# A change to a kernel

A Trainium2 kernel in raw Bass. Each change is traced through the code before it is run; then its result is given, and at the end why.

## The inputs

From the reference program:

~~~python
D_MODEL = 1024
BATCH = 1
SEQ = 256
DEPTH = 1
CHUNK = 64
N_META = 16
Q_BLOCK = 128
ROPE_THETA = 10000.0
NORM_EPS = 1e-6
NEG_INF = -1e30
FOX_HEADS = 8
FOX_HEAD_DIM = 64
DSA_HEADS = 8
Q_RANK = 256
KV_RANK = 128
QK_NOPE_DIM = 64
QK_ROPE_DIM = 32
V_HEAD_DIM = 64
IDX_HEADS = 4
IDX_HEAD_DIM = 64
IDX_ROPE_DIM = 32
IDX_TOPK_MAX = 256
N_EXPERTS = 32
TOP_K = 4
D_EXPERT = D_MODEL
SWIGLU_ALPHA = 1.702
SWIGLU_LIMIT = 7.0
EXPERT_BLOCK = 128
FOX_WIDTH = FOX_HEADS * FOX_HEAD_DIM
DSA_WIDTH = DSA_HEADS * V_HEAD_DIM
IN_SPLITS = (FOX_WIDTH, FOX_WIDTH, FOX_WIDTH, FOX_HEADS, Q_RANK, KV_RANK, QK_ROPE_DIM, IDX_HEAD_DIM, IDX_HEADS, D_MODEL, D_MODEL)
D_IN = sum(IN_SPLITS)
kernel_name = 'hybrid_fox_dsa_moe_meta_layer'
_drawn_inputs = setup_inputs
def setup_inputs(seed: int = 0) -> dict:
    key = jax.random.key(seed)
    ks = jax.random.split(key, 24)
    f32 = jnp.float32
    L = DEPTH
    def nrm(k, shape, scale):
        return jax.random.normal(k, shape, f32) * scale
    def gain(k, shape):
        return 1.0 + 0.02 * jax.random.normal(k, shape, f32)
    return {
        'x': nrm(ks[0], (BATCH, SEQ, D_MODEL), 1.0),
        'meta_tokens': nrm(ks[1], (N_META, D_MODEL), 1.0),
        'norm_mix_g': gain(ks[2], (L, D_MODEL)),
        'w_in': nrm(ks[3], (L, D_MODEL, D_IN), D_MODEL ** -0.5),
        'b_forget': nrm(ks[4], (L, FOX_HEADS), 0.1),
        'q_norm_g': gain(ks[5], (L, Q_RANK)),
        'w_uq': nrm(ks[6], (L, Q_RANK, DSA_HEADS * (QK_NOPE_DIM + QK_ROPE_DIM)), Q_RANK ** -0.5),
        'kv_norm_g': gain(ks[7], (L, KV_RANK)),
        'w_uk': nrm(ks[8], (L, DSA_HEADS, QK_NOPE_DIM, KV_RANK), KV_RANK ** -0.5),
        'w_uv': nrm(ks[9], (L, DSA_HEADS, KV_RANK, V_HEAD_DIM), KV_RANK ** -0.5),
        'w_qidx': nrm(ks[10], (L, Q_RANK, IDX_HEADS * IDX_HEAD_DIM), Q_RANK ** -0.5),
        'kidx_ln_g': gain(ks[11], (L, IDX_HEAD_DIM)),
        'kidx_ln_b': nrm(ks[12], (L, IDX_HEAD_DIM), 0.02),
        'w_branch_a': nrm(ks[13], (L, FOX_WIDTH, D_MODEL), FOX_WIDTH ** -0.5),
        'w_branch_b': nrm(ks[14], (L, DSA_WIDTH, D_MODEL), DSA_WIDTH ** -0.5),
        'w_out': nrm(ks[15], (L, D_MODEL, D_MODEL), D_MODEL ** -0.5),
        'norm_ffn_g': gain(ks[16], (L, D_MODEL)),
        'w_router': nrm(ks[17], (L, D_MODEL, N_EXPERTS), D_MODEL ** -0.5),
        'b_router': nrm(ks[18], (L, N_EXPERTS), 0.01),
        'w_gate_up': nrm(ks[19], (L, N_EXPERTS, D_MODEL, 2 * D_EXPERT), D_MODEL ** -0.5),
        'b_gate_up': nrm(ks[20], (L, N_EXPERTS, 2 * D_EXPERT), 0.01),
        'w_down': nrm(ks[21], (L, N_EXPERTS, D_EXPERT, D_MODEL), D_EXPERT ** -0.5),
        'b_down': nrm(ks[22], (L, N_EXPERTS, D_MODEL), 0.01),
        'norm_final_g': gain(ks[23], (D_MODEL,)),
    }
def setup_inputs(seed=0):
    import zlib
    import numpy as np
    out = dict(_drawn_inputs(seed))
    spreads = {}
    factors = {'kv_norm_g': 3.241, 'b_gate_up': 8.0, 'b_down': 8.0, 'norm_final_g': 2.904}
    for name, (base, spread) in spreads.items():
        noise = np.random.default_rng([zlib.crc32(name.encode()), seed]).standard_normal(out[name].shape)
        drawn = base * np.exp(spread * noise) if base else spread * noise
        out[name] = jnp.asarray(drawn.astype(out[name].dtype))
    for name, factor in factors.items():
        out[name] = (out[name] * factor).astype(out[name].dtype)
    return out
~~~

## The kernel

This version passes the check below. Parts that the changes do not touch are left out, as marked.

~~~python
import concourse.bass as bass
from concourse import mybir
from contextlib import ExitStack
P = 128
D = 1024
SEQ = 256
META = 16
KEYS = META + SEQ
CH = D // P
HEADS = 8
HD = 64
NOPE, ROPE = 64, 32
QK = NOPE + ROPE
QRANK, KVRANK = 256, 128
IH, ID = 4, 64
TOPK_SEL = 64
EXPERTS, TOPK = 32, 4
ARENA = 31800
CAP = 64
PAIRS = EXPERTS // 2
RCOLS = EXPERTS + 2
# ... lines 22 to 26 left out
MID = 8 + QRANK + KVRANK + ROPE + ID + IH
C_GA = C_MID + MID
C_GB = C_GA + D
D_IN = C_GB + D
M_F, M_CQ, M_CKV, M_KR, M_KI, M_IW = 0, 8, 264, 392, 424, 488
TILES = [(P, META), (P, META + P), (META, 0)]
WIDTH = [META + P, META + 2 * P]
K_ID, K_LT, K_ONE, K_FM, K_CM, K_IOTA, K_COS, K_SIN = 0, 128, 256, 384, 656, 928, 992, 1040
K_THR = 1088
# ... lines 36 to 44 stand in the diff
LAST_READ = [("mid", 2)] * 2 + [("ka", 1), ("ka", 3), ("qa", 1), ("qa", 3)] + [("va", 2)] * 2 \
    + [("gate", 2 * m + 1) for m in range(8)] + [("ba", 3)] * 2 + [("bb", 3)] * 2 \
# ... lines 47 to 52 stand in the diff
    jobs += [("xT", 2, 0), ("mid", 2), "vec2"]
    jobs += [("ka", k) for k in range(4)]
# ... lines 55 to 82 left out
def build(nc, x, meta, w_in, b_forget, w_uq, w_uk, w_uv, w_qidx, kln_g, kln_b, w_a, w_b, w_out,
          norm_mix_g, norm_ffn_g, q_norm_g, kv_norm_g, w_router, b_router, w_gu, b_gu, w_dn, b_dn,
# ... lines 85 to 91 left out
    with ctx:
        def sb(name, cols, dt=f32):
            return ctx.enter_context(nc.sbuf_tensor(name, [P, cols], dt))
        def sem(name):
            return ctx.enter_context(nc.semaphore(name))
# ... lines 97 to 103 stand in the diff
        bfor = sb("bfor", HEADS)
        klng = sb("klng", ID)
        klnb = sb("klnb", ID)
        brt = sb("brt", EXPERTS)
        st = sb("st", 64)
        rk = sb("rk", 8 * EXPERTS)
        gates = sb("gates", 2 * RCOLS)
        rank = sb("rank", 2 * RCOLS)
        top8 = sb("top8", 16)
        npf = sb("npf", 4)
        npi = sb("npi", 1, i32)
        arena = sb("arena", ARENA)
        at = [0]
        def take(n):
            at[0] += n
            assert at[0] <= ARENA, at[0]
            return arena[:, at[0] - n:at[0]]
        xs = take(3 * D)
# ... lines 122 to 131 left out
        kk = take(3 * 96).rearrange("p (t n) -> p t n", t=3)
        sq = take(3 * 96)
        logf = take(4 * 24)
        gaS = take(CH * SEQ)
        gbS = take(CH * SEQ)
        oaT = take(4 * SEQ).rearrange("p (c k) -> p c k", c=4)
        obT = take(4 * SEQ).rearrange("p (c k) -> p c k", c=4)
        at[0] = tail = max(at[0], 15 * D)
        xnT = take(CH * KEYS).rearrange("p (c k) -> p c k", c=CH)
# ... lines 141 to 146 left out
        pr = take(3 * KEYS)
        sm = take(3 * KEYS)
# ... lines 149 to 156 stand in the diff
        rt = xs[:, 2048:2048 + 1024]
        gaS = gaS.rearrange("p (c k) -> p c k", c=CH)
        gbS = gbS.rearrange("p (c k) -> p c k", c=CH)
        qcat = qcat.rearrange("p (h k) -> p h k", h=HEADS)
        kcat = kcat.rearrange("p (h k) -> p h k", h=HEADS)
        isc = isc.rearrange("p (t k) -> p t k", t=2)
        wrk = wrk.rearrange("p (t k) -> p t k", t=2)
        selb = selb.rearrange("p (t k) -> p t k", t=2)
        pr = pr.rearrange("p (t k) -> p t k", t=3)
        sm = sm.rearrange("p (t k) -> p t k", t=3)
        rel = rel.rearrange("p (t k) -> p t k", t=3)
        pT = pT.rearrange("p (b t k) -> p b t k", b=4, t=3)
        logf = logf.rearrange("p (a n) -> p a n", a=4)
        at[0] = 0
        hs = take(2 * D).rearrange("p (t n) -> p t n", t=2)
        hT = take(CH * SEQ).rearrange("p (c k) -> p c k", c=CH)
        xg = take(CH * P).rearrange("p (c j) -> p c j", c=CH)
        braw = arena[0:EXPERTS, at[0]:at[0] + 2 * D]
        gl = take(2 * D).rearrange("p (e n) -> p e n", e=2)
# ... lines 176 to 179 left out
        yr = take(D)
# ... lines 181 to 183 left out
        gfin = take(D)
        bdn = take(D)[0:EXPERTS, :]
        which = take(P)[0:EXPERTS, :]
        fin = gl.rearrange("p e n -> p (e n)").rearrange("p (t n) -> p t n", t=2)
        assert at[0] <= tail
        ident = kst[:, K_ID:K_ID + P]
# ... lines 190 to 197 left out
        psum = ctx.enter_context(nc.psum_tensor("psum", [P, 8 * 512], f32))
        bank = [psum[:, n * 512:(n + 1) * 512] for n in range(8)]
        def banks(a, b):
            return psum[:, a * 512:b * 512]
        s_x = [sem(f"x_tile{t}_loaded") for t in range(3)]
        s_vec = sem("feature_vectors_loaded")
# ... lines 204 to 208 left out
        s_btf = sem("biases_transposed")
        s_bT = sem("biases_in_sbuf")
# ... lines 211 to 218 stand in the diff
        s_clear = sem("pool_cleared")
        s_ss = sem("x_squares_summed")
# ... lines 221 to 246 left out
        s_hs = sem("h_scaled")
        s_half = sem("first_half_of_projection_done")
# ... lines 249 to 258 left out
        s_gl = sem("gate_up_rows_in_sbuf")
# ... lines 260 to 281 left out
        def job_bank(name):
            return bank[JOB[name] % ROT]
# ... lines 284 to 287 left out
        def fill_end(last, name):
            last.then_inc(filled[JOB[name] % ROT], 1)
        def wait_filled(eng, name):
            eng.wait_ge(filled[JOB[name] % ROT], JOB[name] // ROT + 1)
        def empty_end(last, name):
            last.then_inc(emptied[JOB[name] % ROT], 1)
# ... lines 294 to 311 stand in the diff
                wait_filled(sp, LAST_READ[n - NSLOT])
            sp.dma_start(dst, src).then_inc(slot_loaded[n % NSLOT], 16)
        def in_cols(sp, n, col, width):
            load(sp, n, slot(n)[:, 0:CH * width].rearrange("p (c n) -> p c n", c=CH),
                 w_in_v[:, :, col:col + width])
        def in_rows(sp, n, w, row):
# ... lines 318 to 324 stand in the diff
            sp.dma_start(kst[:, 0:P], consts[:, 0:P]).then_inc(s_idn, 16)
            in_cols(sp, 0, C_MID, MID // 2)
            sp.dma_start(h1[:, D:2 * D], x[0, P:2 * P, :]).then_inc(s_x[1], 16)
            sp.dma_start(xs[0:META, 2 * D:3 * D], meta).then_inc(s_x[2], 16)
            in_cols(sp, 1, C_MID + MID // 2, MID // 2)
            for k in range(2):
                in_cols(sp, 2 + k, C_KA + 256 * k, 256)
            for k in range(2):
                in_cols(sp, 4 + k, C_QA + 256 * k, 256)
            for k in range(2):
                in_cols(sp, 6 + k, C_VA + 256 * k, 256)
            for k in range(4):
                in_cols(sp, 8 + k, C_GA + 256 * k, 256)
            for k in range(4):
                in_cols(sp, 12 + k, C_GB + 256 * k, 256)
            for k in range(2):
                in_rows(sp, 16 + k, w_a, 256 * k)
            for k in range(2):
                in_rows(sp, 18 + k, w_b, 256 * k)
            for k in range(4):
                in_rows(sp, 20 + k, w_out, 256 * k)
# ... lines 346 to 389 stand in the diff
            n_pass = sp.value_load(npi[0:1, 0:1], min_val=1, max_val=SEQ // CAP)
# ... lines 391 to 397 stand in the diff
                for n in range(2):
                    sp.wait_ge(s_fin, 2 * t + n + 1)
                    col = slice(n * 512, (n + 1) * 512)
                    sp.dma_start(out[0, t * P:(t + 1) * P, col], fin[:, t, col]).then_inc(s_out, 16)
            sp.wait_ge(s_out, 64)
        @block.gpsimd
        def _(pool):
            nc.gpsimd.memset(st[:], 1.0).then_inc(s_clear, 1)
            nc.gpsimd.memset(mid[:, 2, :], 0.0).then_inc(s_clear, 1)
            vector_rows(pool, q_norm_g, LATENT, 2, s_vec2)
            vector_rows(pool, kv_norm_g, LATENT + V_KV - V_Q, 1, s_vec2)
            for dst, src in ((bfor, b_forget), (klng, kln_g), (klnb, kln_b), (brt, b_router)):
                pool.dma_start(dst[:], src.broadcast_to([P, dst.shape[1]])).then_inc(s_late, 16)
            pool.dma_start(kst[:, P:KCOLS], consts[:, P:KCOLS]).then_inc(s_kst, 16)
            pool.dma_start(wuk.rearrange("p (k r) -> p k r", k=4),
                           w_uk[0].rearrange("(k a) n r -> (a n) k r", a=2)).then_inc(s_mixw, 16)
            pool.dma_start(wuv.rearrange("p (h v) -> p h v", h=HEADS),
# ... lines 415 to 422 stand in the diff
            nc.gpsimd.memset(qaT[HD:HD + 1, :, :], 1.0).then_inc(s_clear, 1)
            wait_emptied(pool, "FT")
            for h in range(HEADS):
                pool.dma_start(kaT[HD:HD + 1, h, :], nF[h:h + 1, :]).then_inc(s_nf, 16)
# ... lines 427 to 433 stand in the diff
                sc.wait_ge(s_x[t], 16)
                src = h1[:, t * D:(t + 1) * D] if t < 2 else xs[0:META, 2 * D:3 * D]
                sc.activation(qtok[0:rows, 0, :], src, ACT.Square, accum_out=st[0:rows, t:t + 1]).then_inc(s_ss, 1)
                sc.wait_ge(s_ms, t + 1)
                sc.activation(st[:, 3 + t:4 + t], st[:, 3 + t:4 + t], ACT.Sqrt).then_inc(s_sd, 1)
            def copy_out(name, dst, src):
                wait_filled(sc, name)
                empty_end(sc.activation(dst, src, ACT.Copy), name)
            def strips_out(name, dst, width):
                wait_filled(sc, name)
                for j in range(4):
                    ins = sc.activation(dst[0:META, 2, j * width:(j + 1) * width],
                                        job_bank(name)[32 * j:32 * j + META, 0:width], ACT.Copy)
                empty_end(ins, name)
# ... lines 448 to 455 left out
            sc.activation(e, e, ACT.Exp, scale=-1.0).then_inc(s_ach, 1)
# ... lines 457 to 488 left out
            for n in range(2 * IH):
# ... lines 490 to 494 left out
                ins = sc.activation(rel[:, n % 3, 0:WIDTH[t]], job_bank(name)[:, 0:WIDTH[t]], ACT.Relu,
                                    scale=IH ** -0.5 * ID ** -0.5)
# ... lines 497 to 506 left out
            def output_tile(n):
                sc.wait_ge(s_pv, 4 * n + 4)
                dst = (oaT if n < 2 else obT)[:, :, (n % 2) * P:(n % 2 + 1) * P]
                sc.activation(dst, bank[6 + n % 2].rearrange("p (c k) -> p c k", c=4), ACT.Copy).then_inc(s_on, 1)
            for i, (b, t, h) in enumerate(ITEMS):
# ... lines 512 to 515 left out
                sc.activation(pr[:, i % 3, 0:w], sm[:, i % 3, 0:w], ACT.Exp, scale=-1.0,
                              bias=st[:, 16 + i % 3:17 + i % 3],
                              accum_out=rk[:, i:i + 1]).then_inc(s_exp, 1)
                if i % 2 == 1:
                    name = ("gate", i // 2)
                    dst = (gaS if i < 16 else gbS)[:, i // 2 % CH, :]
                    wait_filled(sc, name)
                    empty_end(sc.activation(dst, job_bank(name)[:, 0:SEQ], ACT.Sigmoid), name)
# ... lines 524 to 526 left out
            sc.dma_start(braw, b_gu[0]).then_inc(s_bias, 16)
            sc.activation(st[:, 60:61], st[:, 61:62], ACT.Sqrt)
            for t in range(2):
                for n in range(2):
                    wait_emptied(sc, ("out", t, n))
                sc.activation(sg.rearrange("p e n -> p (e n)"), h1[:, t * D:(t + 1) * D], ACT.Square,
                              accum_out=st[:, 20 + t:21 + t]).then_inc(s_hss, 1)
# ... lines 534 to 541 stand in the diff
                sc.wait_ge(s_rmx, t + 1)
                sc.activation(rk[:, 64 + 32 * t:96 + 32 * t], rk[:, 32 * t:32 * t + 32], ACT.Exp,
                              bias=st[:, 24 + t:25 + t]).then_inc(s_rex, 1)
            sc.wait_ge(s_btf, 1)
            sc.activation(biasT[:], job_bank(("out", 1, 0)), ACT.Copy).then_inc(s_bT, 1)
            sc.wait_ge(s_np, 1)
            n_pass = sc.value_load(npi[0:1, 0:1], min_val=1, max_val=SEQ // CAP)
            with sc.Fori(0, n_pass) as b:
                with sc.Fori(0, TURNS) as j:
                    turn = sc.snap(b * TURNS + j)
                    for u in range(UNROLL):
                        g = turn * UNROLL + u
                        sc.wait_ge(s_pgf, g + 1)
# ... lines 555 to 561 stand in the diff
                        sc.activation(yr[:, 0:512], bank[2], ACT.Copy).then_inc(s_y, 1)
                        down_done(sc, turn, u)
                        sc.activation(yr[:, 512:D], bank[3], ACT.Copy).then_inc(s_y, 1)
            sc.activation(st[:, 60:61], st[:, 61:62], ACT.Sqrt)
            for t in range(2):
                sc.wait_ge(s_acc[t], n_pass * PAIRS)
                sc.activation(hs[:, t, :], h1[:, t * D:(t + 1) * D], ACT.Square,
# ... lines 569 to 572 left out
        def _(dve):
# ... lines 574 to 579 left out
            def scaled(dst, src, vec, cols):
# ... lines 581 to 589 left out
            def input_scale(t):
                rows = TILES[t][0]
                dve.wait_ge(s_ss, t + 1)
                v.tensor_scalar(st[:, 3 + t:4 + t], st[:, t:t + 1], 1.0 / D, EPS, ALU.mult, ALU.add).then_inc(s_ms, 1)
                dve.wait_ge(s_sd, t + 1)
                link(v.reciprocal(st[:, 3 + t:4 + t], st[:, 3 + t:4 + t]))
                src = h1[:, t * D:(t + 1) * D] if t < 2 else xs[0:META, 2 * D:3 * D]
                v.tensor_scalar(xs[0:rows, t * D:(t + 1) * D], src, st[0:rows, 3 + t:4 + t], None,
                                ALU.mult).then_inc(s_xs, 1)
            def input_features(t):
                rows, col = TILES[t]
                for n in range(2 if t < 2 else 1):
                    name = ("xT", t, n)
                    wait_filled(dve, name)
                    cs = 4 if t < 2 else CH
                    src = job_bank(name)[:, 0:cs * rows].rearrange("p (c k) -> p c k", c=cs)
                    empty_end(scaled(xnT[:, 4 * n:4 * n + cs, col:col + rows], src,
                                     vT[:, V_MIX + 4 * n:V_MIX + 4 * n + cs], [cs, rows]), name)
# ... lines 608 to 614 stand in the diff
                input_scale(t)
                input_features(t)
# ... lines 617 to 622 left out
            wait_filled(dve, "vec2")
            empty_end(v.tensor_copy(vT[:, V_Q:V_ROWS], job_bank("vec2")[:, 0:V_ROWS - V_Q]), "vec2")
            wait_emptied(dve, "vec2")
            ki = mid[:, :, M_KI:M_KI + ID]
            kc = kk[:, :, 0:ID]
# ... lines 628 to 656 left out
            for n, o in enumerate((0, ID)):
                last = rope4(kk[:, :, o:o + 16], kk[:, :, o + 16:o + 32], kk[:, :, o:o + 16],
                             kk[:, :, o + 16:o + 32], cos, sin, tmp3[4 * n:4 * n + 4])
            last.then_inc(s_kk, 1)
# ... lines 661 to 687 left out
            for n in range(2 * IH):
# ... lines 689 to 691 left out
                base = cmask[:, KEYS - w:KEYS] if h == 0 else isc[:, t, 0:w]
# ... lines 693 to 696 left out
            for t in range(2):
                w = WIDTH[t]
                for r in range(TOPK_SEL // 8):
                    src = isc[:, t, 0:w] if r == 0 else wrk[:, t, 0:w]
# ... lines 701 to 705 left out
            for i in range(len(ITEMS) + 2):
                if i < len(ITEMS):
# ... lines 708 to 710 left out
                    scale = (QK if b else HD) ** -0.5
# ... lines 712 to 714 left out
                    ins = v.tensor_tensor_reduce(out=sm[:, i % 3, 0:w], in0=job_bank(("S", i))[:, 0:w],
                                                 in1=mask, scale=-scale, scalar=3e38, op0=ALU.add,
                                                 op1=ALU.min, accum_out=st[:, 16 + i % 3:17 + i % 3])
# ... lines 718 to 725 left out
                if i >= 2:
# ... lines 727 to 731 left out
                    src = job_bank(("PT", k))
# ... lines 733 to 743 left out
            for m in range(4):
                name = ("bb", m)
                wait_filled(dve, name)
                for k in range(2):
                    wait_emptied(dve, ("gate", CH + 2 * m + k))
# ... lines 749 to 769 left out
            def gathered(n):
                for k in range(2):
                    dve.wait_ge(s_gath, n * 2 + (k + 1))
                    scaled(xg[:, 4 * k:4 * k + 4, :], bank[k].rearrange("p (c j) -> p c j", c=4),
                           vT[:, V_FFN + 4 * k:V_FFN + 4 * k + 4], [4, P]).then_inc(s_xg, 1)
            def add_rows(n):
                for t in range(2):
                    dve.wait_ge(s_sc, n * 2 + (t + 1))
                    half = h1[:, t * D:(t + 1) * D]
                    v.tensor_tensor(half, half, banks(4 + 2 * t, 6 + 2 * t), ALU.add).then_inc(s_acc[t], 1)
# ... lines 780 to 788 left out
            def features_out(t, n):
                name = ("hT", t, n)
                wait_filled(dve, name)
                src = job_bank(name).rearrange("p (c k) -> p c k", c=4)
# ... lines 793 to 853 left out
            with dve.Fori(0, n_pass) as b:
                with dve.Fori(0, TURNS) as j:
                    turn = dve.snap(b * TURNS + j)
# ... lines 857 to 862 left out
                    for u in range(UNROLL):
                        g = turn * UNROLL + u
                        pair = j * (2 * UNROLL) + 2 * u
# ... lines 866 to 870 left out
                        gate_pair(bass.ds(pair + 2, 2)).then_inc(s_pick, 1)
                        for e in range(2):
                            rows = banks(6, 8).rearrange("p (m j) -> p m j", m=8)
# ... lines 874 to 890 left out
                    assert step[0] == UNROLL * STEPS
                v.tensor_scalar(rank[:], rank[:], -float(CAP), None, ALU.add).then_inc(s_moe, 1)
                dve.wait_ge(s_moe, (b * TURNS + TURNS) * (UNROLL * STEPS) + (b + 1))
            dve.wait_ge(s_gfin, 16)
            dve.wait_ge(s_fss, 2)
            v.tensor_scalar(st[:, 30:32], st[:, 28:30], 1.0 / D, EPS, ALU.mult, ALU.add).then_inc(s_fms, 1)
            dve.wait_ge(s_fsd, 1)
            link(v.reciprocal(st[:, 30:32], st[:, 30:32]))
            for t in range(2):
                for n in range(2):
                    col = slice(n * 512, (n + 1) * 512)
                    v.scalar_tensor_tensor(fin[:, t, col], h1[:, t * D + n * 512:t * D + (n + 1) * 512],
# ... lines 903 to 905 left out
        def _(pe):
            mm = nc.tensor.matmul
            tr = nc.tensor.transpose
# ... lines 909 to 915 stand in the diff
            for _ in range(WARM_UP):
# ... lines 917 to 923 stand in the diff
                for n in range(2 if t < 2 else 1):
                    name = ("xT", t, n)
                    fill_begin(pe, name)
                    for c in range(4 if t < 2 else CH):
                        ins = tr(job_bank(name)[:, c * rows:(c + 1) * rows],
                                 xs[0:rows, t * D + (4 * n + c) * P:t * D + (4 * n + c + 1) * P],
                                 ident[0:rows, 0:rows])
                    fill_end(ins, name)
            half = MID // 2
            def mid_block(t, s):
                rows, col = TILES[t]
# ... lines 935 to 939 left out
                loaded(s)
                for c in range(CH):
                    ins = mm(job_bank(name)[:, s * half:(s + 1) * half], xnT[:, c, col:col + rows],
# ... lines 943 to 952 left out
            def meta_strips(name, width, weight):
                fill_begin(pe, name)
                chunks = CH if weight(0, 1) is not None else 1
# ... lines 956 to 960 left out
                fill_end(ins, name)
            q = MID // 4
            wait_emptied(pe, ("xT", 2, 0))
            meta_strips(("mid", 2), q, lambda j, c: win(j // 2, half)[:, c, (j % 2) * q:(j % 2 + 1) * q])
# ... lines 965 to 971 stand in the diff
                loaded(s)
                for c in range(CH):
                    ins = mm(job_bank(name)[:, 0:width], win(s)[:, c, k * P:(k + 1) * P],
                             xnT[:, c, cols:cols + width], start=c == 0, stop=c == CH - 1)
                fill_end(ins, name)
# ... lines 977 to 981 left out
            for c in range(2):
                for t in range(2):
                    ins = tr(job_bank(name)[:, c * SEQ + t * P:c * SEQ + (t + 1) * P],
                             mid[:, t, M_CQ + c * P:M_CQ + (c + 1) * P], ident)
            fill_end(ins, name)
# ... lines 987 to 1036 left out
            def fox_values(t):
                name = ("va", t)
                rows, col = TILES[t]
# ... lines 1040 to 1108 left out
            def values(j):
# ... lines 1110 to 1119 left out
                for k in list(range(t + 1)) + [2]:
                    rows = META if k == 2 else P
# ... lines 1122 to 1126 left out
            def branch_block(kind, m):
                b, src, s0 = (0, oaT, 16) if kind == "ba" else (1, obT, 18)
# ... lines 1129 to 1162 left out
            def project(t, n, c0, c1):
# ... lines 1164 to 1166 left out
                for c in range(c0, c1):
                    if t == 0 and n == 0 and c % 2 == 0:
                        pe.wait_ge(s_mg, c // 2 + 1)
                        loaded(20 + c // 2)
                    w = slot(20 + c // 2).rearrange("p (k n) -> p k n", k=2)[:, c % 2, :]
                    ins = mm(job_bank(name), gaS[:, c, t * P:(t + 1) * P], w[:, n * 512:(n + 1) * 512],
                             start=c == 0, stop=c == CH - 1)
                if c1 == CH:
                    fill_end(ins, name)
                return ins
            def residual_features(t, n):
                name = ("hT", t, n)
                fill_begin(pe, name)
# ... lines 1180 to 1186 stand in the diff
                wrv = wr[:].rearrange("p (c e) -> p c e", c=CH)
                for c in range(4 * n, 4 * n + 4):
                    ins = mm(bank[7 - t][:, 0:EXPERTS], hT[:, c, t * P:(t + 1) * P], wrv[:, c, :],
                             start=c == 0, stop=c == CH - 1)
                if n == 1:
                    ins.then_inc(s_rt, 1)
            def gather(k):
                for c in range(4):
                    for t in range(2):
                        ins = mm(bank[k][:, c * P:(c + 1) * P], hs[:, t, (4 * k + c) * P:(4 * k + c + 1) * P],
                                 pick[:, t, :], start=t == 0, stop=t == 1)
                ins.then_inc(s_gath, 1)
            def gather_first(t, k):
                for c in range(4):
                    ins = mm(bank[k][:, c * P:(c + 1) * P], hs[:, t, (4 * k + c) * P:(4 * k + c + 1) * P],
# ... lines 1202 to 1207 left out
            ins.then_inc(s_half, 1)
# ... lines 1209 to 1216 left out
            pe.wait_ge(s_wr, 16)
            route(0, 0)
            route(0, 1)
            residual_features(1, 0)
# ... lines 1221 to 1228 stand in the diff
            wait_emptied(pe, ("out", 1, 0))
            bias_features(0)
# ... lines 1231 to 1234 left out
            mm(rb[:, 96:160], ones, mk[0].unsqueeze(1).broadcast_to([P, 2, EXPERTS]), start=True,
# ... lines 1236 to 1239 left out
            pe.wait_ge(s_hs, 1)
# ... lines 1241 to 1250 left out
            pe.wait_ge(s_hs, 2)
# ... lines 1252 to 1256 left out
                wait_emptied(pe, last_jobs[n])
            def expert_pair(turn, u):
# ... lines 1259 to 1267 stand in the diff
                        ins = tr(bank[6 + m // 4][:, (m % 4) * P:(m % 4 + 1) * P],
                                 gl[:, e, m * P:(m + 1) * P], ident)
                    ins.then_inc(s_tf, 1)
                for e in range(2):
                    for c in range(CH):
                        if e == 0 and c % 4 == 0:
                            pe.wait_ge(s_xg, g * 2 + (c // 4 + 1))
                        if e == 0 and c == 2:
                            pe.wait_ge(s_pick, g + 1)
                            for t in range(2):
                                ins = tr(bank[0][:, t * P:(t + 1) * P], pickg[:, t, :], ident)
# ... lines 1279 to 1293 stand in the diff
                            for n in range(2):
                                for h in range(2):
# ... lines 1296 to 1301 left out
                features(1)
                gather(1)
# ... lines 1304 to 1318 stand in the diff
                for t in range(2):
# ... lines 1320 to 1326 left out
            with pe.Fori(0, n_pass) as b:
                with pe.Fori(0, TURNS) as j:
                    turn = pe.snap(b * TURNS + j)
                    for u in range(UNROLL):
                        expert_pair(turn, u)
_INS = ['x', 'meta_tokens', 'w_in', 'b_forget', 'w_uq', 'w_uk', 'w_uv', 'w_qidx', 'kidx_ln_g', 'kidx_ln_b',
        'w_branch_a', 'w_branch_b', 'w_out', 'norm_mix_g', 'norm_ffn_g', 'q_norm_g', 'kv_norm_g',
        'w_router', 'b_router', 'w_gate_up', 'b_gate_up', 'w_down', 'b_down', 'norm_final_g']
def _constants(np):
# ... lines 1336 to 1344 left out
    half = ROPE // 2
    inv = (np.float32(10000.0) ** (-np.arange(half, dtype=np.float32) / np.float32(half))).astype(np.float32)
    for t, (rows, col) in enumerate(TILES):
# ... lines 1348 to 1373 left out
~~~

## The check

Each version is built for the chip and then run in the instruction-level simulator with its race detector on. The run must end, and the outputs must be finite and agree with the reference within bounds. A version can fail by a data race, a semaphore race, a deadlock, NaN or inf, wrong values, a read of memory that it has not written, or a refusal by the build. The simulator fills memory that was never written with NaN and refuses most reads of bytes that still belong to an earlier tile.

## Change 1, to the kernel above

~~~diff
--- before.py
+++ after.py
@@ -36,9 +36,14 @@
 KCOLS = 1092
 SLOT = 2048
 NSLOT = 8
-ESLOT = 16
 MIX_LOADS = 24
-PAIR_LOADS = 24
+GU_ROWS = 2
+DN_ROWS = 2 * GU_ROWS
+EWIDTH = GU_ROWS * 2 * D
+ESLOT = 2 * NSLOT * SLOT // EWIDTH
+GU_LOADS = CH // GU_ROWS
+DN_LOADS = CH // DN_ROWS
+PAIR_LOADS = 2 * (GU_LOADS + DN_LOADS)
 UNROLL = 2
 TURNS = PAIRS // UNROLL
 USES = UNROLL * PAIR_LOADS // ESLOT
@@ -47,6 +52,7 @@
     + [None] * 2 + [("out", 1, 1)] * 2
 V_MIX, V_FFN, V_Q, V_KV, V_ROWS = 0, 8, 16, 18, 19
 LATENT = 32
+FFN_AT = 64
 def mixer_jobs():
     jobs = ["vec"]
     jobs += [("xT", 0, 0), ("xT", 0, 1), ("mid", 0), ("xT", 1, 0), ("xT", 1, 1), ("mid", 1)]
@@ -97,7 +103,7 @@
         ring = sb("ring", NSLOT * SLOT)
         kst = sb("kst", KCOLS)
         h1 = sb("h1", 2 * D)
-        vraw = sb("vraw", P)
+        vraw = sb("vraw", P * GU_ROWS)
         vT = sb("vT", V_ROWS)
         biasT = sb("biasT", 16 * EXPERTS)
         wr = sb("wr", CH * EXPERTS)
@@ -149,8 +155,8 @@
         selb = take(2 * KEYS)
         wrk = take(2 * KEYS)
         ukT = take(512)
-        assert at[0] - tail >= (ESLOT - NSLOT) * SLOT
-        more = arena[:, tail:tail + (ESLOT - NSLOT) * SLOT]
+        assert at[0] - tail >= NSLOT * SLOT
+        more = arena[:, tail:tail + NSLOT * SLOT]
         rel = oaT.rearrange("p c k -> p (c k)")[:, 0:3 * KEYS]
         wq = gaS.rearrange("p (c n) -> p c n", c=2)
         qtok = gbS.rearrange("p (t n) -> p t n", t=2)
@@ -211,8 +217,9 @@
         s_late = sem("late_vectors_loaded")
         s_wr = sem("router_loaded")
         s_gfin = sem("final_gain_loaded")
-        slot_loaded = [sem(f"slot{n}_loaded") for n in range(ESLOT)]
-        slot_used = [sem(f"slot{n}_used") for n in range(ESLOT)]
+        slot_loaded = [sem(f"slot{n}_loaded") for n in range(NSLOT)]
+        wide_loaded = [sem(f"wide_slot{n}_loaded") for n in range(ESLOT)]
+        wide_used = [sem(f"wide_slot{n}_used") for n in range(ESLOT)]
         last_half = [sem(f"last_chunk_of_expert{e}_loaded") for e in range(2)]
         filled = [sem(f"bank{n}_filled") for n in range(ROT)]
         emptied = [sem(f"bank{n}_emptied") for n in range(ROT)]
@@ -294,18 +301,18 @@
         def wait_emptied(eng, name):
             eng.wait_ge(emptied[JOB[name] % ROT], JOB[name] // ROT + 1)
         def gate_up_done(eng, turn, u, e):
-            k = PAIR_LOADS * u + 8 * e + 7
-            eng.wait_ge(slot_used[place(k)], turn * USES + (k // ESLOT + 1))
+            k = PAIR_LOADS * u + GU_LOADS * e + GU_LOADS - 1
+            eng.wait_ge(wide_used[k % ESLOT], turn * USES + (k // ESLOT + 1))
         def down_done(eng, turn, u):
             k = PAIR_LOADS * u + PAIR_LOADS - 1
-            eng.wait_ge(slot_used[place(k)], turn * USES + (k // ESLOT + 1))
+            eng.wait_ge(wide_used[k % ESLOT], turn * USES + (k // ESLOT + 1))
+        def strided(row, c, j):
+            return row.rearrange("q (b p j) -> q b j p", p=P, j=j)[:, c // j, c % j, :]
         def slot(n):
             return ring[:, (n % NSLOT) * SLOT:(n % NSLOT + 1) * SLOT]
-        def place(k):
-            return (k + NSLOT) % ESLOT
         def eslot(k):
-            n = place(k)
-            return ring[:, n * SLOT:(n + 1) * SLOT] if n < NSLOT else more[:, (n - NSLOT) * SLOT:(n - NSLOT + 1) * SLOT]
+            home, n = divmod(k % ESLOT, ESLOT // 2)
+            return (ring if home else more)[:, n * EWIDTH:(n + 1) * EWIDTH]
         w_in_v = w_in[0].rearrange("(c p) n -> p c n", p=P)
         def load(sp, n, dst, src):
             if n >= NSLOT:
@@ -318,7 +325,7 @@
             load(sp, n, slot(n).rearrange("p (k n) -> p k n", k=2),
                  w[0, row:row + 2 * P, :].rearrange("(k p) n -> p k n", p=P))
         def vector_rows(eng, dram, row, rows, loaded):
-            eng.dma_start(vraw[row:row + rows, :], dram.rearrange("a (c p) -> (a c) p", p=P)).then_inc(loaded, 16)
+            eng.dma_start(vraw[row:row + rows, 0:P], dram.rearrange("a (c p) -> (a c) p", p=P)).then_inc(loaded, 16)
         @block.sync
         def _(sp):
             sp.dma_start(h1[:, 0:D], x[0, 0:P, :]).then_inc(s_x[0], 16)
@@ -346,44 +353,50 @@
             def expert_load(j, kk):
                 u, k = divmod(kk, PAIR_LOADS)
                 pair = j * (2 * UNROLL) + 2 * u
-                if k < 16:
-                    src = w_gu[0, bass.ds(pair + k // 8, 1), (k % 8) * P:(k % 8 + 1) * P, :]
-                    sp.dma_start(eslot(kk), src.rearrange("e p n -> p (e n)")).then_inc(slot_loaded[place(kk)], 16)
-                elif k < PAIR_LOADS - 2:
-                    r = 2 * P * ((k - 16) // 2)
-                    src = w_dn[0, bass.ds(pair + k % 2, 1), r:r + 2 * P, :]
-                    sp.dma_start(eslot(kk).rearrange("p (k n) -> p k n", k=2),
-                                 src.rearrange("e (k p) n -> p (e k) n", p=P)).then_inc(slot_loaded[place(kk)], 16)
-                elif k == PAIR_LOADS - 2:
-                    for half in range(2):
-                        for e in range(2):
-                            r = (CH - 2 + half) * P
-                            sp.dma_start(eslot(kk + e)[:, half * D:(half + 1) * D],
-                                         w_dn[0, bass.ds(pair + e, 1), r:r + P, :].rearrange("e p n -> p (e n)")
-                                         ).then_inc(last_half[e] if half else slot_loaded[place(kk + e)], 16)
+                n = kk % ESLOT
+                if k < 2 * GU_LOADS:
+                    r = (k % GU_LOADS) * GU_ROWS * P
+                    src = w_gu[0, bass.ds(pair + k // GU_LOADS, 1), r:r + GU_ROWS * P, :]
+                    sp.dma_start(eslot(kk), src.rearrange("e (p j) n -> p (e j n)", j=GU_ROWS)
+                                 ).then_inc(wide_loaded[n], 16)
+                    return
+                i, e = divmod(k - 2 * GU_LOADS, 2)
+                rows = w_dn[0, bass.ds(pair + e, 1), i * DN_ROWS * P:(i + 1) * DN_ROWS * P, :].rearrange(
+                    "e (p j) n -> p (e j n)", j=DN_ROWS)
+                if i < DN_LOADS - 1:
+                    sp.dma_start(eslot(kk), rows).then_inc(wide_loaded[n], 16)
+                else:
+                    half = EWIDTH // 2
+                    sp.dma_start(eslot(kk)[:, 0:half], rows[:, 0:half]).then_inc(wide_loaded[n], 16)
+                    if e == 1:
+                        expert_tails(pair, kk)
+            def expert_tails(pair, kk):
+                half = EWIDTH // 2
+                for e in range(2):
+                    rows = w_dn[0, bass.ds(pair + e, 1), D - DN_ROWS * P:D, :].rearrange(
+                        "e (p j) n -> p (e j n)", j=DN_ROWS)
+                    sp.dma_start(eslot(kk - 1 + e)[:, half:EWIDTH], rows[:, half:EWIDTH]).then_inc(last_half[e], 16)
             def rest_of_turn(turn, j):
                 for kk in range(ESLOT, UNROLL * PAIR_LOADS):
-                    sp.wait_ge(slot_used[place(kk)], turn * USES + kk // ESLOT)
-                    if kk % PAIR_LOADS == PAIR_LOADS - 2:
-                        continue
-                    if kk % PAIR_LOADS == PAIR_LOADS - 1:
-                        kk -= 1
+                    sp.wait_ge(wide_used[kk % ESLOT], turn * USES + kk // ESLOT)
                     expert_load(j, kk)
             def whole_pass(turn0):
                 with sp.Fori(0, TURNS - 1) as j:
                     rest_of_turn(turn0 + j, j)
                     for kk in range(ESLOT):
-                        sp.wait_ge(slot_used[place(kk)], (turn0 + j) * USES + USES)
+                        sp.wait_ge(wide_used[kk], (turn0 + j) * USES + USES)
                         expert_load(j + 1, kk)
                 rest_of_turn(turn0 + (TURNS - 1), TURNS - 1)
             sp.wait_ge(s_pv, len(ITEMS) // 2)
             for kk in range(ESLOT):
-                if place(kk) < NSLOT:
-                    job = LAST_READ[MIX_LOADS - NSLOT + place(kk)]
-                    if job is None:
-                        sp.wait_ge(s_half, 1)
-                    else:
-                        wait_filled(sp, job)
+                if kk >= ESLOT // 2:
+                    per = EWIDTH // SLOT
+                    for n in range(per * (kk - ESLOT // 2), per * (kk - ESLOT // 2 + 1)):
+                        job = LAST_READ[MIX_LOADS - NSLOT + n]
+                        if job is None:
+                            sp.wait_ge(s_half, 1)
+                        else:
+                            wait_filled(sp, job)
                 expert_load(0, kk)
             whole_pass(0)
             sp.wait_ge(s_np, 1)
@@ -391,7 +404,7 @@
             with sp.If(n_pass > 1):
                 with sp.Fori(1, n_pass) as b:
                     for kk in range(ESLOT):
-                        sp.wait_ge(slot_used[place(kk)], b * (TURNS * USES))
+                        sp.wait_ge(wide_used[kk], b * (TURNS * USES))
                         expert_load(0, kk)
                     whole_pass(b * TURNS)
             for t in range(2):
@@ -415,8 +428,8 @@
                            w_uv[0].rearrange("h r v -> r h v")).then_inc(s_mixw, 16)
             pool.dma_start(wq[:, :, 0:768], w_uq[0].rearrange("(c p) n -> p c n", p=P)).then_inc(s_mixw, 16)
             pool.dma_start(wq[:, :, 768:1024], w_qidx[0].rearrange("(c p) n -> p c n", p=P)).then_inc(s_mixw, 16)
-            pool.dma_start(wr[:].rearrange("p (c e) -> p c e", c=CH),
-                           w_router[0].rearrange("(c p) e -> p c e", p=P)).then_inc(s_wr, 16)
+            pool.dma_start(wr[:].rearrange("p (b n) -> p b n", b=GU_LOADS),
+                           w_router[0].rearrange("(b p j) e -> p b (j e)", p=P, j=GU_ROWS)).then_inc(s_wr, 16)
             for t in range(2):
                 for n in range(2):
                     wait_filled(pool, ("xT", t, n))
@@ -427,7 +440,8 @@
         @block.scalar
         def _(sc):
             vector_rows(sc, norm_mix_g, V_MIX, CH, s_vec)
-            vector_rows(sc, norm_ffn_g, V_FFN, CH, s_vec)
+            sc.dma_start(vraw[FFN_AT:FFN_AT + GU_LOADS, :],
+                         norm_ffn_g.rearrange("a (c n) -> (a c) n", c=GU_LOADS)).then_inc(s_vec, 16)
             sc.wait_ge(s_clear, 1)
             sc.activation(st[:, 60:61], st[:, 61:62], ACT.Sqrt)
             for t, (rows, _) in enumerate(TILES):
@@ -534,8 +548,9 @@
                 sc.wait_ge(s_hms, t + 1)
                 sc.activation(st[:, 22 + t:23 + t], st[:, 22 + t:23 + t], ACT.Sqrt).then_inc(s_hsd, 1)
                 sc.wait_ge(s_hri, t + 1)
-                sc.activation(hs[:, t, :], h1[:, t * D:(t + 1) * D], ACT.Copy,
-                              scale=st[:, 22 + t:23 + t]).then_inc(s_hs, 1)
+                sc.activation(hs[:, t, :].rearrange("q (b j p) -> q b j p", p=P, j=GU_ROWS),
+                              h1[:, t * D:(t + 1) * D].rearrange("q (b p j) -> q b j p", p=P, j=GU_ROWS),
+                              ACT.Copy, scale=st[:, 22 + t:23 + t]).then_inc(s_hs, 1)
             sc.dma_start(bdn, b_dn[0]).then_inc(s_bdn, 16)
             sc.dma_start(gfin, norm_final_g.rearrange("(a n) -> a n", a=1).broadcast_to([P, D])).then_inc(s_gfin, 16)
             for t in range(2):
@@ -555,7 +570,10 @@
                         sc.activation(pickgT, bank[0][:, 0:2 * P], ACT.Copy).then_inc(s_pgt, 1)
                         for e in range(2):
                             gate_up_done(sc, turn, u, e)
-                            sc.activation(gl[:, e, :], banks(2 + 2 * e, 4 + 2 * e), ACT.Copy).then_inc(s_gl, 1)
+                            sc.activation(gl[:, e, :].rearrange("q (b j p) -> q b j p", p=P, j=DN_ROWS),
+                                          banks(2 + 2 * e, 4 + 2 * e)
+                                          .rearrange("q (b p j) -> q b j p", p=P, j=DN_ROWS),
+                                          ACT.Copy).then_inc(s_gl, 1)
                             sc.wait_ge(s_glu, g * 2 + (e + 1))
                             sc.activation(sg[:, e, :], glu[:, e, :], ACT.Sigmoid, scale=1.702).then_inc(s_sig, 1)
                         sc.wait_ge(s_dn0, g + 1)
@@ -608,7 +626,9 @@
             dve.wait_ge(s_clear, 1)
             input_scale(0)
             wait_filled(dve, "vec")
-            empty_end(v.tensor_copy(vT[:, 0:V_Q], job_bank("vec")[:, 0:V_Q]), "vec")
+            v.tensor_copy(vT[:, V_FFN:V_Q].rearrange("p (b j) -> p b j", j=GU_ROWS),
+                          job_bank("vec")[:, V_FFN:V_Q].rearrange("p (j b) -> p b j", j=GU_ROWS))
+            empty_end(v.tensor_copy(vT[:, 0:V_FFN], job_bank("vec")[:, 0:V_FFN]), "vec")
             wait_emptied(dve, "vec")
             input_features(0)
             for t in (1, 2):
@@ -909,7 +929,7 @@
             def loaded(n):
                 pe.wait_ge(slot_loaded[n % NSLOT], 16 * (n // NSLOT + 1))
             def used(last, n):
-                last.then_inc(slot_used[place(n)], 1)
+                last.then_inc(wide_used[n % ESLOT], 1)
             def win(n, width=256):
                 return slot(n)[:, 0:CH * width].rearrange("p (c n) -> p c n", c=CH)
             pe.wait_ge(s_clear, 2)
@@ -917,7 +937,12 @@
                 mm(bank[7][:, 0:MID], mid[:, 2, 0:P], mid[:, 2, :], start=True, stop=True)
             pe.wait_ge(s_idn, 16)
             pe.wait_ge(s_vec, 32)
-            fill_end(tr(job_bank("vec")[:, 0:V_Q], vraw[0:V_Q, :], ident[0:V_Q, 0:V_Q]), "vec")
+            tr(job_bank("vec")[:, 0:V_FFN], vraw[0:V_FFN, 0:P], ident[0:V_FFN, 0:V_FFN])
+            ffn = vraw[FFN_AT:FFN_AT + GU_LOADS, :].rearrange("q (p j) -> q j p", j=GU_ROWS)
+            for j in range(GU_ROWS):
+                ins = tr(job_bank("vec")[:, V_FFN + j * GU_LOADS:V_FFN + (j + 1) * GU_LOADS], ffn[:, j, :],
+                         ident[FFN_AT:FFN_AT + GU_LOADS, FFN_AT:FFN_AT + GU_LOADS])
+            fill_end(ins, "vec")
             def input_rows(t):
                 rows = TILES[t][0]
                 pe.wait_ge(s_xs, t + 1)
@@ -965,7 +990,7 @@
             n = V_ROWS - V_Q
             pe.wait_ge(s_vec2, 32)
             fill_begin(pe, "vec2")
-            fill_end(tr(job_bank("vec2")[:, 0:n], vraw[LATENT:LATENT + n, :],
+            fill_end(tr(job_bank("vec2")[:, 0:n], vraw[LATENT:LATENT + n, 0:P],
                         ident[LATENT:LATENT + n, LATENT:LATENT + n]), "vec2")
             def feature_major(name, s, k, cols, width):
                 fill_begin(pe, name)
@@ -1180,7 +1205,7 @@
                 wait_emptied(pe, ("out", t, n))
                 for c in range(4):
                     ins = tr(job_bank(name)[:, c * P:(c + 1) * P],
-                             h1[:, t * D + (4 * n + c) * P:t * D + (4 * n + c + 1) * P], ident)
+                             strided(h1[:, t * D:(t + 1) * D], 4 * n + c, GU_ROWS), ident)
                 fill_end(ins, name)
             def route(t, n):
                 wait_emptied(pe, ("hT", t, n))
@@ -1221,8 +1246,9 @@
             project(1, 1, 6, 8)
             def bias_features(m0):
                 for m in range(m0, m0 + 8):
-                    ins = tr(job_bank(("out", 1, 0))[:, m * EXPERTS:(m + 1) * EXPERTS], braw[:, m * P:(m + 1) * P],
-                             ident[0:EXPERTS, 0:EXPERTS])
+                    h, c = divmod(m, CH)
+                    ins = tr(job_bank(("out", 1, 0))[:, m * EXPERTS:(m + 1) * EXPERTS],
+                             strided(braw[:, h * D:(h + 1) * D], c, DN_ROWS), ident[0:EXPERTS, 0:EXPERTS])
                 return ins
             last_jobs = {JOB[name] % ROT: name for name in JOBS[-ROT:]}
             pe.wait_ge(s_bias, 16)
@@ -1259,9 +1285,7 @@
                 g = turn * UNROLL + u
                 base = PAIR_LOADS * u
                 def arrived(k):
-                    n = place(base + k)
-                    before = MIX_LOADS // NSLOT if n < NSLOT else 0
-                    pe.wait_ge(slot_loaded[n], turn * (16 * USES) + 16 * (before + (base + k) // ESLOT + 1))
+                    pe.wait_ge(wide_loaded[(base + k) % ESLOT], turn * (16 * USES) + 16 * ((base + k) // ESLOT + 1))
                 def features(e):
                     pe.wait_ge(s_gl, g * 2 + (e + 1))
                     for m in range(CH):
@@ -1279,15 +1303,17 @@
                             ins.then_inc(s_pgf, 1)
                         if e == 1 and c == 0:
                             pe.wait_ge(s_pick, g + 2)
-                        k = 8 * e + c
-                        arrived(k)
+                        k, j = GU_LOADS * e + c // GU_ROWS, c % GU_ROWS
+                        if j == 0:
+                            arrived(k)
                         for n in range(2):
                             for h in range(2):
                                 ins = mm(bank[2 + 2 * e + n][h * CAP:(h + 1) * CAP, :],
                                          xg[:, c, e * CAP:(e + 1) * CAP],
-                                         eslot(base + k)[:, h * D + n * 512:h * D + (n + 1) * 512],
+                                         eslot(base + k)[:, (2 * j + h) * D + n * 512:(2 * j + h) * D + (n + 1) * 512],
                                          start=c == 0, stop=c == CH - 1)
-                        used(ins, base + k)
+                        if j == GU_ROWS - 1:
+                            used(ins, base + k)
                         if e == 1 and c == 1:
                             features(0)
                         if e == 1 and c == 2:
@@ -1304,15 +1330,16 @@
                 pe.wait_ge(s_act, g * 2 + 2)
                 for c, n in [(c, n) for c in range(CH) for n in range(2)]:
                     for e in range(2):
-                        k = 16 + 2 * (c // 2) + e
-                        if c % 2 == 0 and n == 0:
+                        i, j = divmod(c, DN_ROWS)
+                        k = 2 * GU_LOADS + 2 * i + e
+                        if j == 0 and n == 0:
                             arrived(k)
-                        if c == CH - 1 and n == 0:
+                        if c == CH - DN_ROWS // 2 and n == 0:
                             pe.wait_ge(last_half[e], g * 16 + 16)
                         ins = mm(bank[2 + n][e * CAP:(e + 1) * CAP, :], act[:, e, c * CAP:(c + 1) * CAP],
-                                 eslot(base + k)[:, (c % 2) * D + n * 512:(c % 2) * D + (n + 1) * 512],
+                                 eslot(base + k)[:, j * D + n * 512:j * D + (n + 1) * 512],
                                  start=False, stop=c == CH - 1)
-                        if c % 2 and n:
+                        if j == DN_ROWS - 1 and n:
                             used(ins, base + k)
                     if c == CH - 1 and n == 0:
                         ins.then_inc(s_dn0, 1)
~~~

### Trace

1. The diff, hunk by hunk.
 - Constants: GU_ROWS=2, DN_ROWS=4, EWIDTH=4096, ESLOT=2·8·2048/4096=8, GU_LOADS=4, DN_LOADS=2, PAIR_LOADS=12, USES=24/8=3; `FFN_AT=64`.
 - `vraw` grows to 256 columns; `more` keeps 16384 columns.
 - `slot_loaded` drops to 8 semaphores; `wide_loaded` and `wide_used` (8 each) are new.
 - `gate_up_done`, `down_done` and `eslot` are renumbered; `place` goes; `strided` is new.
 - `vector_rows` writes columns 0:P.
 - SP: expert loads, `expert_tails`, turn loops and first-use waits.
 - Pool: `wr` layout. ACT: the `norm_ffn_g` load, `hs` order, `gl` order. DVE: `vT` copy in two.
 - PE: `used`, the "vec" transposes, "vec2" slice, residual features, bias features, `arrived`, gate/up and down indices.

2. Space. In bytes per partition: ring 65536, kst 4368, h1 8192, vraw 1024, vT 76, biasT 2048, wr 1024, bfor/klng/klnb/brt 672, st 256, rk 1024, gates and rank 544, top8 64, npf and npi 20, arena 127200. The sum is 212048; the limit is about 208 KiB. Rounding each tensor to 32 bytes adds about 112. It fits by under 1 KiB. Semaphores fall from 32 to 24.

3. Does the feature order agree on the gate/up side? `src.rearrange("e (p j) n -> p (e j n)", j=GU_ROWS)` puts row 256b+2p+j on partition p, at columns 2048j. The matmul reads `(2 * j + h) * D + n * 512` with c=2b+j. The stationary partner `xg` comes from `hs`, written as `"q (b j p)"` from `"q (b p j)"`, so `hs` chunk c holds feature 256b+2p+j at place p. Both views have extents q, 4, 2, 128. The orders match.

4. Is the gain permuted too? `vraw[64+b, 2p+j]` = g[256b+2p+j]. The transposes put it in PSUM column 8+4j+b; the DVE copy reads `"p (j b) -> p b j"` and writes vT column 8+2b+j, which is 8+c. All sixteen PSUM columns are written before being read. `gathered` multiplies chunk c by that column.

5. Router: `"(b p j) e -> p b (j e)"` lands w[256b+2p+j] at column 64b+32j+e = 32c+e, which `wrv[:, c, :]` reads. `residual_features` transposes `strided(..., 4 * n + c, GU_ROWS)`, giving the same feature 256b+2p+j. The order is consistent.

6. Down side. ACT writes `gl` chunk m=4b+j from bank columns 512b+4p+j. `bias_features` takes `strided(braw[:, h * D:(h + 1) * D], c, DN_ROWS)`: the same permutation for each half, with m=8h+c kept. Row 512i+4p+j of `w_dn` is on partition p at column 1024j, and c=4i+j in the matmul. The bias lines that consume `biasT` are omitted, but its column meaning is unchanged up to the permutation shared with `gl`.

7. Load counts, first turn. Loads kk 0..3 go to `more`, 4..7 to the ring. `arrived` wants 16·(kk//8+1): kk=0 wants 16, kk=8 wants 32, kk=23 wants 48. Each use of a slot adds 16 to `wide_loaded`, the split loads k=10,11 included, because their tails count on `last_half`. Turn 7 starts at 7·48=336, after 21 uses. The counts agree, and the new semaphores carry no mixer offset.

8. Reuse. `rest_of_turn` for kk=8 waits `wide_used[0]` ≥ 3·turn+1, the use of kk=0; kk=23 waits slot 7 ≥ 3·turn+2, the use of kk=15. The next turn's kk 0..7 wait ≥ 3·turn+3. A second pass waits b·24. PE increments at the last column half of the chunk: j=1 for gate/up, j=3 with n=1 for down. No early release appears.

9. Can the tail arrive after it is read? Half of a down slot is 2048 columns, j=0 and 1. For i=1 the tail begins at c=6; `if c == CH - DN_ROWS // 2 and n == 0` waits `last_half[e]` at c=6. The tails are issued at kk=11 and 23, after both slots' waits, into `eslot(kk - 1 + e)`.

10. Could two tails of `last_half[e]` be in flight and fill one count? The Trainium skill's page on DMA warns of exactly that. Pair 1's tail is issued after kk=23's wait on the use of kk=15, a gate chunk of pair 1. PE issues that after pair 0's down matmuls, which waited for pair 0's full 16. The next turn's kk=10 waits on kk=2 of that turn, likewise. At most one is in flight.

11. Deadlock: each SP wait looks eight loads back, and PE consumes no load that depends on a later release. Down consumes 8,9 then 10,11, whose tails need only slots 2 and 3 freed by gate/up. For pair 1, kk=16 needs kk=8, used in pair 0. No cycle is found.

12. First ring reuse: kk=4 covers slots 0,1 and waits `LAST_READ[16]`, `[17]`; kk=5 takes 18,19; kk=6 takes the two `None` through `s_half`; kk=7 waits `("out", 1, 1)`. Both old slots are covered each time. `more` sits behind `sp.wait_ge(s_pv, len(ITEMS) // 2)`, and its extent has not moved.

13. ACT's `gate_up_done`: k=12u+4e+3. For u=0, e=1, k=7 it waits slot 7 ≥ 3·turn+1. For u=1, e=0, k=15 it waits slot 7 ≥ 3·turn+2. These are the last chunks whose increments PE gives after writing banks 2+2e and 3+2e.

14. The DVE pair on `vT`: the first copy has no increment. `empty_end` sits on the second, followed by `wait_emptied(dve, "vec")`. The PSUM page calls the VectorE queue strict FIFO, and the increment comes from a later engine instruction; `rope4`'s single `last.then_inc(s_kk, 1)` uses the same form. The two writes are disjoint, and the bank cannot be refilled before the second copy ends.

15. The "vec" transposes: row operands start at partition 0 and then 64, and all write the same bank. Data and identity share start partition 64, which is a legal row position. `s_vec` at 32 covers both ACT loads and `s_idn` the identity. Is the pair of row tiles a collision? The Trainium skill's PSUM page states that different row tiles must not write one bank at the same time and that nothing in hardware orders them. Nothing between `tr(... vraw[0:V_FFN, 0:P] ...)` and the `ffn` transposes separates them. On silicon this is a real hazard; the columns are disjoint and the matmuls are one engine's queue, so whether a simulator's detector that looks between engines sees it is undetermined. It remains the open suspicion.

16. Operands: the strided PE reads are fp32 with element steps 2 and 4 inside one row; the ACT views have one partition dim and three element dims. The merged DMA sources have e of size 1, and j and n contiguous, at 16 KiB per partition.

17. Weighing: permutations, counts, reuse and tails all close. The riskiest new access is the second half of the down slot, closed by `pe.wait_ge(last_half[e], g * 16 + 16)` at c=6. The remaining doubt is the row-tile pair in the "vec" bank, a possible conflict, and the thin space margin. The forecast is a pass.

Verdict before the run: it passes the check (chance of passing: 76 in 100).

### Result

The version failed with a data race.

~~~text
PsumBankConflict: PSUM bank conflict (core 0): PE WRITE(psum) and the earlier PE WRITE(psum) both use PSUM bank 0, partitions 0-31, and nothing orders them: the earlier instruction is PE instruction #4 and engine PE is only synchronized with PE instructions through #0. PSUM collision: two Tensor Engine matmuls from different row tiles (stationary operands at SBUF partitions 0 and 64, tiling mode 32x128) write the same PSUM bank quadrant (partitions 0-127 and 0-127) without ordering. The PE array runs different row tiles of one tiling mode concurrently; on trn2 this is NRT error 1004 (PSUM_COLLISION) at 4 or more fp32 columns per matmul and silently wrong sums at 1-2 columns.
Prior Instruction I-2038 :  PE Matmult wait:S[feature_vectors_loaded]>=32 out=[dt.float32@psum_set:[[4096, 128], [1, 8]]] in=[dt.float32@kst_set:[[1092, 8], [1, 8]], dt.float32@vraw_set:[[256, 8], [1, 128]]] start_tensor_calc=True stop_tensor_calc=True is_transpose=True tile_size=(32, 128) tile_position=(0, 0) 
Current Instruction I-2039 :  PE Matmult out=[dt.float32@psum_set+8:[[4096, 128], [1, 4]]] in=[dt.float32@kst_set+69952:[[1092, 4], [1, 4]], dt.float32@vraw_set+16384:[[256, 4], [2, 128]]] start_tensor_calc=True stop_tensor_calc=True is_transpose=True tile_size=(32, 128) tile_position=(64, 0) 
~~~

## Trying a fix

Step 15's open suspicion is the fault: I-2038 transposes `vraw[0:V_FFN, 0:P]` on row tile 0, I-2039 the first `ffn` slice on row tile 64, both into bank 0. `FFN_AT = 64` split them. The repair needs a completion wait between them; a semaphore costs no SBUF.

~~~diff
--- before.py
+++ after.py
@@ -208,4 +208,5 @@
         s_x = [sem(f"x_tile{t}_loaded") for t in range(3)]
         s_vec = sem("feature_vectors_loaded")
+        s_mixt = sem("mix_gain_transposed")
         s_vec2 = sem("latent_vectors_loaded")
         s_idn = sem("identity_loaded")
@@ -938,5 +939,6 @@
             pe.wait_ge(s_idn, 16)
             pe.wait_ge(s_vec, 32)
-            tr(job_bank("vec")[:, 0:V_FFN], vraw[0:V_FFN, 0:P], ident[0:V_FFN, 0:V_FFN])
+            tr(job_bank("vec")[:, 0:V_FFN], vraw[0:V_FFN, 0:P], ident[0:V_FFN, 0:V_FFN]).then_inc(s_mixt, 1)
+            pe.wait_ge(s_mixt, 1)
             ffn = vraw[FFN_AT:FFN_AT + GU_LOADS, :].rearrange("q (p j) -> q j p", j=GU_ROWS)
             for j in range(GU_ROWS):
~~~

The increment sits on the first transpose itself, so the wait for 1 orders its PSUM write before both `ffn` transposes, which share row tile 64. The semaphore is used once, and the change itself freed eight, so neither a count nor space is at risk. No cycle arises, since the transpose needs nothing later. The remaining risk is a fault hidden behind this early stop: the two-part `vT` copy or the rewritten expert loads. Steps 8, 9 and 10 hold on recount, so a pass is likely. Chance of passing: 84 in 100.

The patched version passed the check.

The run confirms that the completion wait removes the reported collision and that no hidden fault stopped the check; the patched version was not run on a chip. It cures the fault: `s_mixt` is raised by the first transpose itself, and both `ffn` transposes come after the wait. What it gives up is any overlap of that transpose with the `ffn` pair, and one semaphore. The change's feature order stays whole. A wait is not the only possible repair: transposes that share one row tile, or that write different banks, would not meet the rule either.

## Why change 1 failed

The deciding rule is in the message and in the Trainium skill's PSUM page: different row tiles must not access one PSUM bank at the same time, and software must order them. Disjoint columns do not help. Before the change, one transpose of `vraw[0:V_Q, :]` filled the whole "vec" job from one row tile.

A chip can meet the fault: the skill page and the message both give error 1004 at 4 or more columns, and these transposes write 8 and 4. Not run on a chip.

The trace in hindsight. Step 15 had the fault in hand and step 17 let it go. It cited the rule, noted that nothing separates the transposes and called it a hazard on silicon, then left open whether a detector might look only "between engines"; the run shows that it looks within one engine's queue too. A documented collision with no ordering should have decided the verdict; the partitions 0 and 64, the same `job_bank("vec")` and the missing wait are all printed.

Step 15's remark that the columns are disjoint and the queue is one engine's gives no protection: the page limits TensorE writes from different row tiles explicitly.

Step 14 holds. The first `vT` copy carries no increment, but the second copy follows it on the same in-order engine, and `wait_emptied(dve, "vec")` waits for the second's increment before `vT` is read. The patched version leaves that copy pair as it was and passes.

To carry over. When a change moves a TensorE operand to another start partition, compare its row tile with that of every neighbouring matmul or transpose writing the same PSUM bank; without an ordering wait, different row tiles can collide even on disjoint columns.
